# A change to a kernel

A Trainium2 kernel in raw Bass. Each change is traced through the code before it is run; then its result is given, and at the end why.

## The inputs

From the reference program:

~~~python
D_MODEL = 1024
BATCH = 1
SEQ = 256
DEPTH = 1
SB_HEADS = 8
SB_HEAD_DIM = 64
SB_WIDTH = SB_HEADS * SB_HEAD_DIM
SB_BLOCK = 128
GLA_HEADS = 4
GLA_DK = 64
GLA_DV = 128
GLA_KW = GLA_HEADS * GLA_DK
GLA_VW = GLA_HEADS * GLA_DV
GLA_RANK = 16
GLA_TAU = 16.0
GLA_CHUNK = 64
D_FF = 2816
CONV_WIDTH = 3
EPS = 1e-6
IN_SIZES = (SB_WIDTH, SB_WIDTH, SB_WIDTH,
            GLA_KW, GLA_KW, GLA_VW, GLA_VW,
            GLA_RANK,
            D_MODEL, D_MODEL)
IN_TOTAL = sum(IN_SIZES)
D_POOL = D_MODEL // 2
POOL_WINDOWS = (2, 4, 8, 16)
N_POOL_GROUPS = len(POOL_WINDOWS)
POOL_GROUP_DIM = D_POOL // N_POOL_GROUPS
V_HEAD_DIM = 64
N_HEADS = (D_MODEL // 2) // V_HEAD_DIM
D_ATTN = N_HEADS * V_HEAD_DIM
D_MIX = D_POOL + D_ATTN
QK_NOPE_DIM = 64
QK_ROPE_DIM = 32
QK_DIM = QK_NOPE_DIM + QK_ROPE_DIM
Q_LORA_RANK = D_MODEL // 4
KV_LORA_RANK = D_MODEL // 8
ROPE_THETA = 10000.0
Q_BLOCK = 128
D_IN_PROJ = D_POOL + Q_LORA_RANK + KV_LORA_RANK + QK_ROPE_DIM
N_EXPERTS = 32
def setup_inputs(seed=0):
    out = dict(first_inputs(seed))
    for name, value in second_inputs(seed + 1).items():
        if name != "x":
            out[name + "_2"] = value
    return out
def setup_inputs(seed=0):
    import zlib
    import numpy as np
    out = dict(_drawn_inputs(seed))
    spreads = {}
    factors = {'b_gate': 2.955, 'conv_b': 3.005, 'b_gate_up_2': 8.0, 'b_down_2': 8.0, 'b_router_2': 3.091}
    for name, (base, spread) in spreads.items():
        noise = np.random.default_rng([zlib.crc32(name.encode()), seed]).standard_normal(out[name].shape)
        drawn = base * np.exp(spread * noise) if base else spread * noise
        out[name] = __import__('jax').numpy.asarray(drawn.astype(out[name].dtype))
    for name, factor in factors.items():
        out[name] = (out[name] * factor).astype(out[name].dtype)
    return out
~~~

## The kernel

This version passes the check below. Parts that the changes do not touch are left out, as marked.

~~~python
from contextlib import ExitStack
import numpy as np
import concourse.bass as bass
from concourse import mybir
from concourse.alu_op_type import AluOpType as ALU
F32 = mybir.dt.float32
F32R = mybir.dt.float32r
I32 = mybir.dt.int32
U32 = mybir.dt.uint32
ACT = mybir.ActivationFunctionType
X = mybir.AxisListType.X
P = 128
# ... lines 13 to 15 left out
KT = D // P
# ... lines 17 to 25 left out
HALF = ROPE // 2
QL, KVL = 256, 128
E, TOPK, FE = 32, 4, 1024
SWIGLU_ALPHA, SWIGLU_LIMIT = 1.702, 7.0
SLOTS = 64
OVER = (T * TOPK) // (SLOTS + 1)
JOBS = E + OVER + 1
RING = 6
CW = 2048
GU, DN = 8, 4
# ... lines 36 to 42 stand in the diff
VEC_B = dict(b_alpha=0, gla_g=2, b_pool=6, pool_scale=10, g_q_a=14, g_kv_a=16, g_out_pool=17, g_out_attn=21,
             b_gate=25)
ROWS_A, ROWS_B = 128, 41
RESULTS = (
    [("vec", "dve")] + [(f"xT{b}{h}", "dve") for h in range(2) for b in range(2)] + [("vecb", "dve")]
    + [("sbq0", "act"), ("sbq1", "act"), ("sbk0", "act"), ("sbk1", "act"), ("sbv0", "dve"), ("sbv1", "dve")]
    + [(f"z{h}", "act") for h in range(4)] + [("gq", "dve"), ("gk", "dve")]
    + [(f"z{h}", "act") for h in range(4, 8)] + [("gv0", "dve"), ("gv1", "dve"), ("ga", "dve")]
    + [("gr0", "act"), ("gr1", "act"), ("al", "dve")]
    + [(f"c{h}", "dve") for h in range(4)] + [(f"gate{n}", "act") for n in range(4)]
# ... lines 53 to 76 left out
        self.order, self.s, self.banks, self.first, self.after = order, s, banks, first, after
# ... lines 78 to 141 left out
def load_vectors(g, queue, table, places, landed):
    for name, r0 in places.items():
        m = g.w["vectors"][name]
# ... lines 145 to 154 left out
def build(nc, w, out):
    with ExitStack() as ctx:
# ... lines 157 to 159 left out
            def new(name, shape, dtype=F32):
                return stack.enter_context(nc.sbuf_tensor(name, [P, *shape], dtype))
# ... lines 162 to 166 left out
        for phase in (t.vectors, t.mixer, t.branches, t.ffn, t.attention, t.entry, t.last_out, t.experts):
            with ExitStack() as stack:
                phase(into(stack))
        t.h_n = t.x_n
# ... lines 171 to 182 left out
            gpsimd_program(g, pool)
        @block.scalar
        def _(act):
            scalar_program(g, act)
        @block.vector
        def _(dve):
            vector_program(g, dve)
        @block.tensor
        def _(pe):
# ... lines 192 to 207 stand in the diff
    return (2 * q + part) % PLACES, (6 * q + PLACES + part) // PLACES + 1
def half_used(g, job, part, i):
    if part == PAIRS - 1 and i == 1:
        return g.s.gu_full, job * 2 + 2
    if part < PAIRS:
        return g.s.gu_used, job * (GU - 1) + (2 * part + i + 1)
    return g.s.d_used, job * DN + 2 * (part - PAIRS) + i + 1
def part_used(g, job, part):
    return half_used(g, job, part, 1)
def nth(m, o, per, add):
    return o * per + add if m is None else m * per + (o * per + add)
def chunk(g, n, shape):
    k, m = shape
    return g.t.ring[:, n % RING, 0:k * m].rearrange("p (k m) -> p k m", k=k)
def split_used(g, n):
    return (g.s.w_used, n // 2 + 1) if n % 2 == 0 else g.r1.filled(g.first[n][2])
def split_parts(g, n):
    hi, lo = g.t.w_hi[:, n % HI, :], g.t.ring_r[:, n % RING, :]
    return hi.rearrange("p (k m) -> p k m", k=4), lo.rearrange("p (k m) -> p k m", k=4)
def sync_program(g, sp):
    s, w, t = g.s, g.w, g.t
    def load(n, src, shape):
        sp.dma_start(chunk(g, n, shape), src).then_inc(s.landed[n % RING], 16)
    load_vectors(g, sp, t.vec_a, VEC_A, s.vec_in)
    sp.wait_ge(s.x_in[0], 16)
    for n, (src, shape, _) in enumerate(g.first):
        if n == 3:
            sp.wait_ge(s.vec_b_in, 16 * (len(VEC_B) + 1))
        if n >= RING + SPLIT:
            sp.wait_ge(*g.r1.filled(g.first[n - RING][2]))
        elif n >= RING:
            sp.wait_ge(*split_used(g, n - RING))
# ... lines 240 to 242 left out
    def load_ffn(i, kind, turns=0, i0=0):
        n = ffn_chunk(g, kind, i0)
        dst = t.ring[:, n % RING, :].rearrange("p (k m) -> p k m", k=2 if kind == "o" else KT)
# ... lines 246 to 249 left out
        sp.dma_start(dst, src).then_inc(s.landed[n % RING], 16)
    for i, kind in ((0, "a"), (0, "g"), (1, "a"), (0, "o"), (1, "g"), (2, "a")):
        n = ffn_chunk(g, kind, i)
        sp.wait_ge(*g.r1.filled(g.first[n - RING][2]))
        load_ffn(i, kind, 0, i)
    sp.wait_ge(s.ff_a, 1)
    load_ffn(1, "o", 0, 1)
    with sp.Fori(0, (FF_STEPS - 3) // 2) as m:
        for q in range(2):
            sp.wait_ge(s.ff_g, m * 2 + (q + 1))
            load_ffn(m * 2 + (q + 2), "g", m, q + 2)
            sp.wait_ge(s.ff_a, m * 2 + (q + 2))
            load_ffn(m * 2 + (q + 3), "a", m, q + 3)
            sp.wait_ge(s.ff_o, m * 2 + (q + 1))
            load_ffn(m * 2 + (q + 2), "o", m, q + 2)
    sp.wait_ge(s.ff_g, FF_STEPS - 2)
# ... lines 266 to 275 stand in the diff
        sp.dma_start(stage_place(g, place), part(e, k)).then_inc(s.staged[place], 16)
    former = [("o", 3), ("g", 2), ("a", 1), ("o", 2), ("g", 1), ("o", 1)]
    for n, (src, shape, _) in enumerate(g.second):
        if n < RING:
            kind, back = former[n]
            sp.wait_ge({"a": s.ff_a, "g": s.ff_g, "o": s.ff_o}[kind], FF_STEPS + 1 - back)
        else:
            sp.wait_ge(*g.r2.filled(g.second[n - RING][2]))
        load(g.n_second + n, src, shape)
        if n == RING - 1:
            load_stage(1, 2, 0)
    sp.wait_ge(*g.r2.filled("pm0"))
    load_part(0, 0)
    sp.wait_ge(*g.r2.drained("s7"))
    for q in range(4):
# ... lines 291 to 297 stand in the diff
    sp.wait_ge(*g.r2.filled("av1"))
# ... lines 299 to 305 stand in the diff
    def last_job(e):
        return sp.value_load(t.job_last[0:1, bass.ds(e, 1)], min_val=0, max_val=E + OVER - 1)
    def next_part(e, last, k):
        sp.wait_ge(*part_used(g, last, k))
        load_part(e, k)
    sp.wait_ge(s.routed, ROUTED["jobs"])
    last = last_job(0)
    for k in range(2):
        next_part(1, last, k)
    with sp.Fori(0, (STAGED - 2) // 2) as m:
        for q in range(2):
            for k in range(PARTS):
                if k < PLACES:
                    sp.wait_ge(s.in_place[k + PARTS - PLACES], m * 32 + 16 * (q + 2))
                else:
                    sp.wait_ge(s.in_place[k - PLACES], m * 32 + 16 * (q + 3))
# ... lines 322 to 328 stand in the diff
        sp.wait_ge(*part_used(g, last, k))
        if k in HALVED:
            for i in range(2):
                cols = slice(2 * D * i, 2 * D * i + 2 * D)
                sp.dma_start(pair_slot(g, k)[:, cols], part(E - 1, k)[:, cols]).then_inc(s.half_in[k, i], 16)
        else:
            load_part(E - 1, k)
    for k in HALVED:
        for i in range(2):
            sp.wait_ge(s.half_in[k, i], 16)
        sp.sem_inc(s.in_place[k], 16)
# ... lines 340 to 351 left out
def gpsimd_program(g, pool):
    s, t = g.s, g.t
    step = Steps(pool, s.pool_step)
    def triangle(ap, op, sign, fill, n=P):
        step(pool.affine_select(out=ap, in_=ap, compare_op=op, fill=fill, base=0, pattern=[[sign, n]],
                                channel_multiplier=-sign))
    step(pool.memset(t.ident[:], 0.0))
    triangle(t.ident[:], ALU.not_equal, 1, 1.0)
# ... lines 360 to 387 left out
    pool.tensor_tensor(t.w_router[:], t.w_router[:], spread(vec(t, "ffn_norm", 0, KT), E), ALU.mult).then_inc(s.gains, 1)
# ... lines 389 to 398 left out
    def ffn_lo(i, i0):
        slot = ffn_chunk(g, "g", i0) % RING
# ... lines 401 to 403 left out
        pool.tensor_tensor(t.ff_lo[:, 1, :], t.ring[:, slot, :], t.ff_hi[:, slot, :].bitcast(F32),
# ... lines 405 to 412 left out
    with pool.Fori(0, (FF_STEPS - 1) // 2) as m:
        ffn_lo(m * 2 + 1, 1)
        ffn_lo(m * 2 + 2, 2)
    slot = slot_use(g.n_second + 1)[0]
    pool.wait_ge(s.pa_rounded, 2)
    pool.tensor_tensor(t.ring_r[:, slot, entry_cols(1)], t.ring[:, slot, entry_cols(1)],
# ... lines 419 to 444 left out
    pool.sem_inc(s.consts2, 1)
# ... lines 446 to 473 left out
    for q in range(4):
        step(pool.iota(t.iota_i[32 * q:32 * q + 32, 0:1], pattern=[[0, 1]], base=0, channel_multiplier=1))
        step(pool.tensor_copy(t.before4[0:E, 32 * q:32 * q + 32], t.before[0:E, 0:E]))
        step(pool.tensor_tensor(t.upto4[0:E, 32 * q:32 * q + 32], t.before[0:E, 0:E], t.ident[0:E, 0:E], ALU.add))
# ... lines 478 to 486 left out
    for c in range(2):
        slot = slot_use(g.n_second + 9 + c)[0]
        pool.wait_ge(s.pa_rounded, ENTRY + c + 1)
        pool.tensor_tensor(t.ring_r[:, slot, :], t.ring[:, slot, :], t.pa_hi[:, c, :].bitcast(F32),
# ... lines 491 to 496 left out
    def put_in_place(last, k, place, landed):
        pool.wait_ge(s.staged[place], landed)
        for i in range(2):
            pool.wait_ge(*half_used(g, last, k, i))
            pool.sem_inc(s.turn_begun, 1)
            for q in (2 * i, 2 * i + 1):
                cols = slice(D * q, D * q + D)
                ins = pool.tensor_copy(pair_slot(g, k)[:, cols], stage_place(g, place)[:, cols])
        ins.then_inc(s.in_place[k], 16)
    last = last_job(0)
    for place in range(PLACES):
        put_in_place(last, 2 + place, place, 16)
    with pool.Fori(0, (STAGED - 2) // 2) as m:
        for q in range(2):
            last = last_job(m * 2 + (q + 1))
# ... lines 512 to 517 stand in the diff
    step = Steps(act, s.act_step)
    for b in range(NB):
        act.dma_start(t.h[:, b, :], w["x"][b * P:(b + 1) * P, :]).then_inc(s.x_in[b], 16)
    def square(name, sem, value, b=0, scratch=None):
        k = NORM_AT[name]
        act.wait_ge(sem, value)
        scratch = t.x_n[:, 0, :] if scratch is None else scratch
# ... lines 525 to 531 stand in the diff
                  allow_slow_non_contiguous=True).then_inc(s.pos_in, 16)
    act.dma_start(t.w_ga[:], w["w_in"][:, OFF_GA:OFF_GA + RANK].rearrange("(k p) n -> p k n", p=P)).then_inc(
        s.small_in, 16)
    act.dma_start(t.w_alpha[0:RANK, :], w["w_alpha_up"]).then_inc(s.small_in, 16)
    def take(r, name, dst, src, scale=1.0, fn=ACT.Copy):
        act.wait_ge(*r.filled(name))
        act.activation(dst, src, fn, scale=scale).then_inc(r.drained(name)[0], 1)
    def pair(r, name):
        return r.bank(name)[:].rearrange("p (k n) -> p k n", k=2)
    def w_hi(n):
# ... lines 542 to 545 left out
        act.activation(t.w_hi[:, n % HI, :], t.ring[:, n % RING, :], ACT.Copy).then_inc(s.w_rounded, 1)
# ... lines 547 to 551 left out
    for n in range(2):
        take(r1, f"sbq{n}", t.sb_q[:, 2 * n:2 * n + 2, :], pair(r1, f"sbq{n}"), scale=SB_D ** -0.5)
# ... lines 554 to 558 left out
    for n in range(2):
        take(r1, f"sbk{n}", t.sb_k[:, 2 * n:2 * n + 2, :], pair(r1, f"sbk{n}"))
# ... lines 561 to 563 left out
    act.activation(t.w_ga_hl[:, 0], t.w_ga[:], ACT.Copy).then_inc(s.w_ga_rounded, 1)
# ... lines 565 to 568 left out
        step(act.activation(dst, dst, ACT.Exp, scale=-1.0))
        act.activation(dst, dst, ACT.Ln, bias=1.0).then_inc(done, 1)
    for half in range(2):
# ... lines 572 to 578 left out
    for n in range(2):
        take(r1, f"gr{n}", t.gr[:, 2 * n:2 * n + 2, :], pair(r1, f"gr{n}"))
# ... lines 581 to 587 left out
    def gate(n):
        act.wait_ge(*r1.filled(f"gate{n}"))
        if n >= 4:
            for i in range(2):
                ins = act.activation(t.gates[:, 2 * n + i, :], pair(r1, f"gate{n}")[:, i, :], ACT.Sigmoid,
# ... lines 593 to 597 left out
        for i in range(2):
            ins = act.activation(t.gates[:, 2 * n + i, :], pair(r1, f"gate{n}")[:, i, :], ACT.Identity,
# ... lines 600 to 618 left out
    for n in range(2):
        act.wait_ge(*r1.filled(f"att{n}"))
        for q in range(2):
            rows = slice(CH * q, CH * q + CH)
            ins = act.activation(t.att[rows, 4 * n:4 * n + 4, rows],
                                 r1.bank(f"att{n}")[rows].rearrange("p (k n) -> p k n", k=4)[:, :, rows], ACT.Copy)
# ... lines 625 to 632 left out
    def o_high(n):
        pair_of = slice(2 * n, 2 * n + 2)
        act.wait_ge(*r1.drained(f"o{n}"))
        act.activation(t.o_hi[:, pair_of, :], t.o_sb[:, pair_of, :], ACT.Copy).then_inc(s.o_rounded, 1)
    def gla_high(n):
        pair_of = slice(2 * n, 2 * n + 2)
        act.wait_ge(*r1.drained(f"ogt{n}"))
        act.activation(t.gla_hi[:, pair_of, :], t.o_glaT[:, pair_of, :], ACT.Copy).then_inc(s.o_rounded, 1)
    def y_turned_high(f):
        act.wait_ge(s.y_ready, f + 1)
        act.activation(t.y_hi_T[:, f, :], t.y_T[:, f, :], ACT.Copy).then_inc(s.y_rounded, 1)
# ... lines 644 to 670 left out
    def ffn_hi(kind, turns, i0):
        n = ffn_chunk(g, kind, i0)
        act.wait_ge(s.landed[n % RING], turns * 16 + 16 * (n // RING + 1))
        act.activation(t.ff_hi[:, n % RING, :], t.ring[:, n % RING, :], ACT.Copy).then_inc(s.ff_hi_done, 1)
    def ffn_step(i, q, turns, i0):
# ... lines 676 to 683 left out
        act.activation(t.u_hi[:, q], t.ff_u[:, q], ACT.Copy).then_inc(s.u_hi_done, 1)
    def h_high(h):
        for b in range(NB):
            act.wait_ge(*r1.drained(f"hT{b}{h}"))
            act.activation(h_part(t.h_hi, b, h), h_part(t.h_nT, b, h), ACT.Copy).then_inc(s.h_rounded, 1)
# ... lines 689 to 696 left out
    with act.Fori(0, (FF_STEPS - 3) // 2) as m:
# ... lines 698 to 701 left out
    def entry_rounded(c):
        slot, value = slot_use(g.n_second + c)
        act.wait_ge(s.landed[slot], value)
        act.activation(entry_high(g, c)[:, entry_cols(c)], t.ring[:, slot, entry_cols(c)],
                       ACT.Copy).then_inc(s.pa_rounded, 1)
    def rows_rounded(b, h):
        rows, toks = slice(4 * h, 4 * h + 4), slice(b * P, b * P + P)
        act.wait_ge(*r2.drained(f"nT{b}{h}"))
        act.activation(t.h_n_hi[:, rows, toks], t.h_nT2[:, rows, toks], ACT.Copy).then_inc(s.h_rounded, 1)
# ... lines 711 to 727 left out
    for b in range(NB):
        act.activation(t.h[:, b, :], t.x_n[:, b, :], ACT.Copy,
# ... lines 730 to 734 left out
    for b in range(NB):
        for n in range(2):
# ... lines 737 to 739 left out
            step(act.activation(t.k_tok[:, b, hs, 0:NOPE], src[:, :, 0:NOPE], ACT.Copy))
            act.activation(t.v_tok[:, b, hs, :], src[:, :, NOPE:], ACT.Copy).then_inc(r2.drained("kv00")[0], 1)
    for n in range(4):
        take(r2, f"kT{n}", t.k_T[0:QK, 2 * n:2 * n + 2, :], pair(r2, f"kT{n}")[0:QK])
    act.wait_ge(s.gains, 4)
    for n in (1, 0):
        act.wait_ge(*r2.filled(f"pm{n}"))
        for i in range(2):
            f = 2 * n + i
            act.activation(t.y_pool[:, f, :], pair(r2, f"pm{n}")[:, i, :], ACT.Identity, bias=t.pool_b2[:, f:f + 1],
                           scale=t.pool_g2[:, f:f + 1]).then_inc(s.pool_y, 1)
        for i in range(2):
            f = 2 * n + i
            ins = act.activation(t.y_sq[:, f, :], pair(r2, f"pm{n}")[:, i, :], ACT.Square, bias=t.pool_b1[:, f:f + 1],
# ... lines 754 to 767 left out
    for c in range(2):
        slot, value = slot_use(g.n_second + 9 + c)
        act.wait_ge(s.landed[slot], value)
        act.activation(t.pa_hi[:, c, :], t.ring[:, slot, :], ACT.Copy).then_inc(s.pa_rounded, 1)
# ... lines 772 to 774 left out
    act.activation(t.bias_hl[:], t.bias_raw[:], ACT.Copy).then_inc(s.bias_hi, 1)
    act.wait_ge(*r2.filled("av1"))
    for k in (2, 3):
        act.activation(t.ya_hi[:, k, :], r2.bank("av1")[:, (k - 2) * T:(k - 1) * T], ACT.Copy,
                       scale=vec(t, "g_out_attn", k)).then_inc(s.ya_rounded_act, 1)
    act.activation(t.y_att[:, 1, :], r2.bank("av1")[:], ACT.Square).then_inc(s.ya_squared, 1)
    act.wait_ge(s.ya_split, 1)
    act.activation(t.y_att[:, 0, :], r2.bank("av0")[:], ACT.Square).then_inc(r2.drained("av0")[0], 1)
    for b in range(NB):
        take(r2, f"rT{b}0", t.h_T[:, 0:4, b * P:(b + 1) * P], r2.bank(f"rT{b}0")[:].rearrange("p (k n) -> p k n", k=4))
    square("moe", *r2.drained("pa10"))
    for b in range(NB):
# ... lines 787 to 793 stand in the diff
    act.preload_act_table(ACT.Sigmoid)
    act.wait_ge(s.pos_turned, 1)
    act.activation(t.pos_T[0:E, :], g.banks[4][0:E, 0:T], ACT.Copy).then_inc(s.pos_T_ready, 1)
    def y_high(m, o):
        act.wait_ge(s.mix_ready, nth(m, o, 2, 2))
        act.wait_ge(s.combined, nth(m, o, 2, 2))
        act.wait_ge(s.d_used, nth(m, o, DN, DN))
        act.activation(t.y_hi[:], g.banks[4][:], ACT.Copy, scale=t.slot_gate[:, 0:1]).then_inc(s.y_hi_ready, 1)
    def mix(m, o, bank):
        act.wait_ge(s.weights_turned, nth(m, o, 1, 1))
        act.wait_ge(s.combined, nth(m, o, 2, 2))
        act.activation(t.spread[:], bank[:, 0:T], ACT.Copy).then_inc(s.mix_ready, 1)
        act.activation(t.slot_gate[:], bank[:, T:T + 1], ACT.Copy).then_inc(s.mix_ready, 1)
# ... lines 807 to 811 left out
    def turned_act(m, o):
        act.wait_ge(s.act_turned, nth(m, o, 1, 1))
        for q in range(2):
            act.activation(t.act_T[:, 2 * q:2 * q + 2, :],
                           g.banks[7][:, 256 * q:256 * q + 256].rearrange("p (k n) -> p k n", k=2),
                           ACT.Copy).then_inc(s.act_T_ready, 1)
# ... lines 818 to 828 left out
    with act.Fori(0, early + 2) as m:
# ... lines 830 to 839 left out
    for c in range(2):
        act.wait_ge(s.end_gained, c + 1)
        act.activation(t.h[:, 1, 512 * c:512 * c + 512], t.bias_raw[:, 512 * c:512 * c + 512], ACT.Copy,
# ... lines 843 to 848 left out
def vector_program(g, dve):
    s, t, w, r1, r2 = g.s, g.t, g.w, g.r1, g.r2
    step = Steps(dve, s.dve_step)
# ... lines 852 to 881 left out
    bank, done = out_of(r1, "vec")
# ... lines 883 to 888 left out
        bank, done = out_of(r1, f"{prefix}{b}{h}")
        dve.tensor_tensor(dst[:, 4 * h:4 * h + 4, b * P:(b + 1) * P], bank[:].rearrange("p (k n) -> p k n", k=4),
                          spread(vec(t, gain, 4 * h, 4), P), ALU.mult).then_inc(done, 1)
    def split_lo(n):
        dve.wait_ge(s.w_rounded, n + 1)
        dve.tensor_tensor(t.ring_r[:, n % RING, :], t.ring[:, n % RING, :], t.w_hi[:, n % HI, :].bitcast(F32),
# ... lines 895 to 900 left out
    split_lo(0)
    x_whole = t.x_n[:].rearrange("p b (k n) -> p (b k) n", n=T)
    for h in range(2):
        for b in range(NB):
            turned("xT", x_whole, "norm_mix", b, h)
        dve.wait_ge(*r1.drained(f"xT1{h}"))
        dve.wait_ge(s.x_rounded, 2 * h + 2)
        ks = slice(4 * h, 4 * h + 4)
        dve.tensor_tensor(t.x_lo[:, ks, :], x_whole[:, ks, :], t.x_hi[:, ks, :].bitcast(F32),
# ... lines 910 to 917 stand in the diff
    dve.wait_ge(s.early_consts, 1)
    dve.wait_ge(s.pos_in, 16)
    step(dve.tensor_copy(t.pos_f[:], t.pos_i[:]))
    sin_arg, cos_arg = t.ang[:, 0], t.ang[:, 1]
    for b in range(NB):
        step(dve.tensor_scalar(sin_arg[:, b, :], t.inv_freq[:], t.pos_f[:, b:b + 1], None, ALU.mult))
    step(dve.tensor_scalar(t.turns[:], sin_arg, float(1 / (2 * np.pi)), None, ALU.mult))
    step(dve.tensor_copy(t.turns_i[:], t.turns[:]))
    step(dve.tensor_copy(t.turns[:], t.turns_i[:]))
# ... lines 927 to 932 left out
        step(dve.scalar_tensor_tensor(out=sin_arg, in0=t.turns[:], scalar=-part, in1=sin_arg, op0=ALU.mult,
                                      op1=ALU.add))
# ... lines 935 to 948 left out
        bank, done = out_of(r1, f"sbv{b}")
        dve.tensor_copy(t.sb_v[:, b, :], bank[:]).then_inc(done, 1)
    def two(r, name):
        bank, done = out_of(r, name)
# ... lines 953 to 957 left out
        step(dve.scalar_tensor_tensor(out=t.sb_s[:, hs, :], in0=t.z[:, hs, :], scalar=0.0, in1=t.sb_l[:, hs, :],
                                      op0=ALU.max, op1=ALU.add))
# ... lines 960 to 974 left out
    bank, done = two(r1, "gq")
    dve.tensor_scalar(t.g_q[:], bank, GLA_DK ** -0.5, None, ALU.mult).then_inc(done, 1)
    bank, done = two(r1, "gk")
# ... lines 978 to 982 left out
        bank, done = out_of(r1, f"gv{b}")
        dve.tensor_copy(t.g_v[:, b, :], bank[:]).then_inc(done, 1)
    split_lo(12)
    bank, done = out_of(r1, "ga")
    dve.tensor_copy(t.ga_T[0:RANK, :], bank[0:RANK, 0:T]).then_inc(done, 1)
    split_lo(13)
    bank, done = two(r1, "al")
# ... lines 990 to 1018 left out
        bank, done = two(r1, f"o{n}")
# ... lines 1020 to 1023 left out
        step(dve.scalar_tensor_tensor(out=t.gr[:, f, :], in0=t.gr[:, f, :], scalar=vec(t, "gla_g", f),
                                      in1=t.gr_e[:, f, :], op0=ALU.mult, op1=ALU.mult))
# ... lines 1026 to 1066 left out
    for n in range(2):
        bank, done = two(r1, f"ogt{n}")
        pair = slice(2 * n, 2 * n + 2)
        dve.tensor_tensor(t.o_glaT[:, pair, :], bank, t.gr[:, pair, :], ALU.mult).then_inc(done, 1)
# ... lines 1071 to 1081 left out
        bank, done = two(r1, f"y{f}")
# ... lines 1083 to 1097 left out
        bank, done = out_of(r1, f"wo{n}{b}")
        cols = slice(512 * n, 512 * n + 512)
        dve.tensor_tensor(t.h[:, b, cols], t.h[:, b, cols], bank[:], ALU.add).then_inc(done, 1)
    def ffn_lo(kind, i, i0):
        slot = ffn_chunk(g, kind, i0) % RING
# ... lines 1103 to 1105 left out
        dve.tensor_tensor(t.ff_lo[:, ffn_rest(kind, i0), :], t.ring[:, slot, :], t.ff_hi[:, slot, :].bitcast(F32),
# ... lines 1107 to 1127 left out
    for b in range(NB):
        dve.tensor_scalar(t.h_diag[:, b, :], t.ident[:], rstd("ffn", b), None, ALU.mult).then_inc(s.h_diag_ready, 1)
    bank, done = out_of(r1, "rb1")
# ... lines 1131 to 1134 left out
    def ffn(i, q, i0):
# ... lines 1136 to 1151 left out
        dve.sem_inc(s.ff_conv, 1)
# ... lines 1153 to 1164 left out
    with dve.Fori(0, (FF_STEPS - 3) // 2) as m:
# ... lines 1166 to 1177 left out
        bank, done = out_of(r2, f"nT{b}{h}")
        dve.tensor_tensor(t.h_nT2[:, 4 * h:4 * h + 4, b * P:(b + 1) * P], bank[:].rearrange("p (k n) -> p k n", k=4),
                          spread(t.gain2[:, 4 * h:4 * h + 4], P), ALU.mult).then_inc(done, 1)
    def entry_rest(c):
        slot = slot_use(g.n_second + c)[0]
        dve.wait_ge(s.pa_rounded, c + 1)
        dve.tensor_tensor(t.ring_r[:, slot, entry_cols(c)], t.ring[:, slot, entry_cols(c)],
# ... lines 1185 to 1209 left out
    for b in range(NB):
        dve.tensor_scalar(t.diag[:, b, :], t.ident[:], rstd("attn", b), None, ALU.mult).then_inc(s.diag_ready, 1)
# ... lines 1212 to 1227 left out
    bank, done = out_of(r2, "rb")
# ... lines 1229 to 1236 left out
        bank, done = two(r2, f"u{n}")
        dve.tensor_tensor(t.u_pad[:, 2 * n:2 * n + 2, 16:], bank,
                          t.token_scale[:].unsqueeze(1).to_broadcast([P, 2, T]), ALU.mult).then_inc(done, 1)
    bank, done = two(r2, "qlT")
    dve.tensor_tensor(t.ql_T[:], bank, spread(vec(t, "g_q_a", 0, 2), T), ALU.mult).then_inc(done, 1)
    bank, done = out_of(r2, "kvT")
# ... lines 1243 to 1262 left out
        bank, done = two(r2, f"qT{n}")
# ... lines 1264 to 1266 left out
        bank, done = out_of(r2, f"s{h}")
# ... lines 1268 to 1275 left out
    bank, done = out_of(r2, "pss")
# ... lines 1277 to 1279 left out
    dve.sem_inc(s.msq_ready, 1)
# ... lines 1281 to 1293 left out
        bank, done = out_of(r2, f"{name}{n}{b}")
# ... lines 1295 to 1305 left out
    bank = r2.bank("av0")
# ... lines 1307 to 1311 left out
    bank, done = out_of(r2, "av1")
# ... lines 1313 to 1324 left out
    dve.sem_inc(s.msq_ready, 1)
# ... lines 1326 to 1342 left out
        bank, done = out_of(r2, f"lg{b}")
# ... lines 1344 to 1357 left out
    bank, done = out_of(r2, "rk")
# ... lines 1359 to 1386 left out
    step(dve.scalar_tensor_tensor(out=t.over[0:E, :], in0=g.banks[5][0:E, 0:1], scalar=float(2 * SLOTS),
                                  in1=t.over[0:E, :], op0=ALU.is_gt, op1=ALU.add))
    dve.scalar_tensor_tensor(out=t.over[0:E, :], in0=g.banks[5][0:E, 0:1], scalar=float(3 * SLOTS),
                             in1=t.over[0:E, :], op0=ALU.is_gt, op1=ALU.add).then_inc(s.routed, 1)
    def take_x(m, o):
# ... lines 1392 to 1397 left out
        gain = spread(t.gain_x[:, bass.ds(half * 4, 4)], SLOTS)
# ... lines 1399 to 1403 left out
        dve.tensor_copy(t.h_half[:], t.h_n[:, :, bass.ds(other * 512, 512)]).then_inc(s.half_ready, 1)
    dve.wait_ge(s.gathered, 1)
    dve.tensor_tensor(t.x_T[:], g.banks[6][:].rearrange("p (k n) -> p k n", k=KT), spread(t.gain_x[:], SLOTS),
# ... lines 1407 to 1410 left out
    step(dve.scalar_tensor_tensor(out=t.job_sel[:], in0=t.iota_f[:], scalar=t.span[:, 1:2], in1=t.sel_tmp[:],
                                  op0=ALU.is_le, op1=ALU.mult))
# ... lines 1413 to 1466 left out
    dve.sem_inc(s.added, 4)
    next_job(None, 1)
    dve.wait_ge(s.h_ready, NB)
    dve.tensor_copy(t.h_half[:], t.h_n[:, :, 0:512]).then_inc(s.half_ready, 1)
    dve.wait_ge(s.gathered, 2)
    dve.tensor_tensor(t.x_part[:], g.banks[6][:, 0:4 * SLOTS].rearrange("p (k n) -> p k n", k=4),
                      spread(t.gain_x[:, 4:8], SLOTS), ALU.mult).then_inc(s.x_parted, 1)
# ... lines 1474 to 1499 left out
    with dve.Fori(0, early) as m:
# ... lines 1501 to 1506 left out
    bank = {at: g.banks[n] for at, n in LAST_BANK.items()}
# ... lines 1508 to 1527 left out
def tensor_program(g, pe):
# ... lines 1529 to 1534 left out
    def landed(n):
        slot, value = slot_use(n)
        pe.wait_ge(s.landed[slot], value)
    def halves(n, m):
        return [chunk(g, n + k // 4, (4, m))[:, k % 4, :] for k in range(KT)]
    def turn_quarter(r, name, src, b, h):
        bank = open_bank(r, f"{name}{b}{h}")
        for k in range(4):
            f = 4 * h + k
            ins = pe.transpose(bank[:, k * P:(k + 1) * P], src[:, b, f * P:(f + 1) * P], t.ident[:])
# ... lines 1545 to 1557 left out
        bank = open_bank(r, name)
# ... lines 1559 to 1564 left out
    def awake(n, bank):
        for _ in range(n):
            pe.matmul(banks[bank][:, 0:P], t.ident[:], t.ident[:], start=True, stop=True)
    pe.wait_ge(s.early_consts, 1)
    awake(6, 7)
    pe.wait_ge(s.vec_in, 16 * len(VEC_A))
    bank = open_bank(r1, "vec")
    pe.transpose(bank[:, 0:ROWS_A], t.vec_a[0:ROWS_A, :], t.ident[0:ROWS_A, 0:ROWS_A]).then_inc(s.filled, 1)
    awake(4, 7)
    for h in range(2):
        for b in range(NB):
            pe.wait_ge(s.x_n_ready, b + 1)
# ... lines 1577 to 1585 stand in the diff
        if part == 0:
            pe.wait_ge(s.w_rounded, n + half + 1)
        if part == 2:
            pe.wait_ge(s.w_split, n + half + 1)
        hi, lo = split_parts(g, n + half)
        return (hi, hi, lo)[part], (t.x_hi, t.x_lo, t.x_hi)[part]
    def split_T(names, n, order=WHOLE, ready=None):
        into = [open_bank(r1, name) for name in names]
        for half, part in order:
            if ready is not None:
# ... lines 1596 to 1608 left out
        for half, part in WHOLE:
# ... lines 1610 to 1629 left out
        bank = open_bank(r1, f"z{h}")
# ... lines 1631 to 1643 left out
    bank = open_bank(r1, "ga")
# ... lines 1645 to 1654 left out
        bank = open_bank(r1, f"c{h}")
        sp = t.sb_s[:, h, :]
# ... lines 1657 to 1661 left out
        bank = open_bank(r1, f"o{n}")
# ... lines 1663 to 1675 left out
    bank = open_bank(r1, "kend")
    for b in range(NB):
        for k in range(2):
            c0 = (2 * b + k) * P
            ins = pe.transpose(bank[:, c0:c0 + P], t.dec_e[:, k, b * P:(b + 1) * P], t.ident[:])
# ... lines 1681 to 1686 left out
        bank = open_bank(r1, f"att{n}")
# ... lines 1688 to 1696 left out
        bank = open_bank(r1, f"ds{n}")
# ... lines 1698 to 1709 left out
        bank = open_bank(r1, f"og{b}")
# ... lines 1711 to 1726 left out
        bank = open_bank(r1, f"y{f}") if q == 0 else r1.bank(f"y{f}")
# ... lines 1728 to 1743 left out
    for n in range(2):
        bank = open_bank(r1, f"ogt{n}")
        for h in (2 * n, 2 * n + 1):
            for b in range(NB):
                c0 = (h % 2) * T + b * P
                ins = pe.transpose(bank[:, c0:c0 + P], t.o_n[:, b, GLA_DV * h:GLA_DV * (h + 1)], t.ident[:])
# ... lines 1750 to 1756 left out
        for half, part in ((0, 0), (0, 1), (1, 0), (1, 1), (0, 2), (1, 2)):
# ... lines 1758 to 1788 left out
    def ffn_parts(kind, i, i0):
        slot = ffn_chunk(g, kind, i0) % RING
        pe.wait_ge(s.ff_lo_pool if kind == "g" else s.ff_lo_dve, ffn_made(kind, i)[1])
        kt = 2 if kind == "o" else KT
        return (t.ff_hi[:, slot, :].rearrange("p (k m) -> p k m", k=kt),
# ... lines 1794 to 1816 left out
    def ffn_out(i, i0, q, b, c):
        w_hi, w_lo = ffn_parts("o", i, i0)
        end = i0 == FF_STEPS - 1
        for k in range(2):
            for part, (ut, wt) in enumerate(((t.u_hi, w_hi), (t.u_hi, w_lo), (t.u_lo, w_hi))):
                last = end and k == 1 and part == 2
                ins = pe.matmul(banks[2 * b + c][:], ut[:, q, k, b * P:(b + 1) * P],
                                wt[:, k, 512 * c:512 * c + 512], start=False, stop=last,
                                skip_group_check=not last)
# ... lines 1826 to 1832 left out
    bank = open_bank(r1, "rb1")
# ... lines 1834 to 1838 left out
    with pe.Fori(0, (FF_STEPS - 1) // 2) as m:
# ... lines 1840 to 1856 left out
    def entry_parts(c):
        slot, cols = slot_use(n + c)[0], entry_cols(c)
        return [w[:, cols].rearrange("p (k m) -> p k m", k=4) for w in (entry_high(g, c), t.ring_r[:, slot, :])]
# ... lines 1860 to 1877 left out
    bank = open_bank(r2, "lat0")
# ... lines 1879 to 1883 left out
    bank = open_bank(r2, "lat1")
# ... lines 1885 to 1889 left out
    def u_block(bank, i, j, part, k0=0, k1=KT):
# ... lines 1891 to 1903 left out
    bank = open_bank(r2, "rb")
# ... lines 1905 to 1912 left out
    bank = open_bank(r2, "qlT")
    for k in range(2):
        for b in range(NB):
            ins = pe.transpose(bank[:, k * T + b * P:k * T + (b + 1) * P], t.lat_n[:, b, k * P:(k + 1) * P], t.ident[:])
    ins.then_inc(s.filled, 1)
    bank = open_bank(r2, "kvT")
    for b in range(NB):
        ins = pe.transpose(bank[:, b * P:(b + 1) * P], t.lat_n[:, b, QL:QL + KVL], t.ident[:])
# ... lines 1921 to 1939 left out
    def bias(m, o):
# ... lines 1941 to 1944 left out
        pe.sem_inc(s.turn_begun, 1)
# ... lines 1946 to 1952 left out
    def keep_awake(n):
        for _ in range(n):
            pe.matmul(banks[7][:, 0:T], t.ident[:], t.h_T[:, 0, :], start=True, stop=True)
    def turn_heads(prefix, src):
        for m in range(4):
            bank = open_bank(r2, f"{prefix}{m}")
            for h in (2 * m, 2 * m + 1):
                for b in range(NB):
                    c0 = (h % 2) * T + b * P
                    ins = pe.transpose(bank[0:QK, c0:c0 + P], src[b][:, h, :], t.ident[:])
# ... lines 1963 to 1971 left out
        bank = open_bank(r2, f"pm{m}")
# ... lines 1973 to 1977 left out
        bank = open_bank(r2, f"s{h}")
# ... lines 1979 to 1991 left out
    bank = open_bank(r2, "pss")
# ... lines 1993 to 2005 left out
    for h in range(MH):
        pe.wait_ge(s.prob_scaled, h + 1)
        bank = open_bank(r2, f"pt{h}")
        for k in range(3):
            ins = pe.transpose(bank[:, k * P:(k + 1) * P], t.score[:, h, k * P:(k + 1) * P], t.ident[:])
# ... lines 2011 to 2014 left out
        bank = open_bank(r2, f"av{n}")
# ... lines 2016 to 2024 left out
    def attended_out(c, b):
        bank, slot = open_bank(r2, f"pa{c}{b}"), slot_use(n + 9 + c)[0]
# ... lines 2027 to 2029 left out
        w_hi, w_lo = ([m[:, 512 * k:512 * k + 512] for k in range(4)] for m in (t.pa_hi[:, c, :], t.ring_r[:, slot, :]))
# ... lines 2031 to 2056 left out
        bank = open_bank(r2, f"lg{b}") if h == 0 else r2.bank(f"lg{b}")
# ... lines 2058 to 2071 left out
    keep_awake(3)
    pe.wait_ge(s.routed, ROUTED["mask"])
    bank = open_bank(r2, "rk")
    pe.matmul(bank[:, 0:E], t.before[:], t.mask[:, 0, :], start=True, stop=True)
    pe.matmul(bank[:, E:2 * E], t.ones[:], t.mask[:, 0, :], start=True, stop=False)
    pe.matmul(bank[:, E:2 * E], t.before[:], t.mask[:, 1, :], start=False, stop=True).then_inc(s.filled, 1)
    for b in range(NB):
        ins = pe.matmul(banks[5][0:E, 0:1], t.mask[:, b, :], t.ones[:, 0:1], start=(b == 0), stop=(b == 1))
    ins.then_inc(s.counted, 1)
# ... lines 2081 to 2087 stand in the diff
        ins.then_inc(s.gathered, 1)
    def gather(m, o):
        pe.wait_ge(s.picked, nth(m, o, 4, 2))
# ... lines 2091 to 2097 stand in the diff
        ins.then_inc(s.gathered, 1)
    def gate_up(m, o, e, pair):
        if pair == 0:
            pe.wait_ge(s.x_ready, nth(m, o, 2, 2))
        pe.wait_ge(s.in_place[pair], e * 16 + 16)
        last = pair == PAIRS - 1
        for i, n in ((0, 0), (1, 0), (0, 1), (1, 1)) if last else ((0, 0), (0, 1), (1, 0), (1, 1)):
            c = 2 * pair + i
            for half in range(2):
                rows, c0 = slice(SLOTS * half, SLOTS * half + SLOTS), FE * n + 512 * half
                ins = pe.matmul(banks[n][rows, :], t.x_T[:, c, :], job_slot(g, c)[:, c0:c0 + 512], start=False,
                                stop=(c == GU - 1), skip_group_check=True)
            if last and i == 1:
# ... lines 2111 to 2113 left out
    def gate_up_last(pair):
        for i in range(2):
            pe.wait_ge(s.half_in[pair, i], 16)
            c = 2 * pair + i
            for n in range(2):
                for half in range(2):
                    rows, c0 = slice(SLOTS * half, SLOTS * half + SLOTS), FE * n + 512 * half
                    ins = pe.matmul(banks[n][rows, :], t.x_T[:, c, :], job_slot(g, c)[:, c0:c0 + 512], start=False,
                                    stop=(c == GU - 1), skip_group_check=True)
                if c == GU - 1:
# ... lines 2124 to 2126 left out
    def turn_act(m, o):
# ... lines 2128 to 2130 left out
        for k in range(4):
            ins = pe.transpose(banks[7][:, k * P:(k + 1) * P], t.act[:, k:512:4], t.ident[:])
        ins.then_inc(s.act_turned, 1)
    def turn_weights(m, o, bank):
# ... lines 2135 to 2137 left out
        for b in range(NB):
            pe.transpose(bank[:, b * P:(b + 1) * P], t.mix_in[:, b, :], t.ident[:])
# ... lines 2140 to 2170 left out
    def rows_so_far(b, c):
        pe.matmul(banks[LAST_BANK[b, c]][:], t.ident[:], t.h[:, b, 512 * c:512 * c + 512], start=(b == 0), stop=False,
# ... lines 2173 to 2183 left out
    def down(m, o, e, final=False):
        if m is not None or o > 0:
            pe.wait_ge(s.y_ready_moe, nth(m, o, 1, 0))
        for c in range(DN):
            if c < 2:
                pe.wait_ge(s.act_T_ready, nth(m, o, 2, c + 1))
            if final and c >= 2:
                pe.wait_ge(s.half_in[PAIRS + 1, c - 2], 16)
            elif c % 2 == 0:
                pe.wait_ge(s.in_place[PAIRS + c // 2], e * 16 + 16)
            for i in range(2):
                k = 2 * (c % 2) + i
                for half in range(2):
                    rows, c0 = slice(SLOTS * half, SLOTS * half + SLOTS), D * i + 512 * half
                    ins = pe.matmul(banks[4][rows, :], t.act_T[:, k, SLOTS * (c // 2):SLOTS * (c // 2) + SLOTS],
                                    job_slot(g, GU + c)[:, c0:c0 + 512], start=(c == 0 and i == 0),
                                    stop=(c == DN - 1 and i == 1), skip_group_check=True)
            ins.then_inc(s.d_used, 1)
    pe.sem_inc(s.combined, 2)
# ... lines 2203 to 2209 left out
    gate_up(None, 0, 0, 0)
    bank = open_bank(r2, "gT")
    pe.wait_ge(s.routed, ROUTED["sel"])
    pe.matmul(banks[3][0:1, 0:JOBS], t.part32[0:E, :], t.job_sel[0:E, :], start=True, stop=True)
    pe.matmul(banks[3][0:1, 64:64 + E], t.span[0:E, 1:2], t.ident[0:E, 0:E], start=True,
              stop=True).then_inc(s.order_made, 1)
    pe.wait_ge(s.routed, ROUTED["gates"])
    for b in range(NB):
        ins = pe.transpose(banks[4][0:E, b * P:(b + 1) * P], t.pos_e[:, b, :], t.ident[:])
    ins.then_inc(s.pos_turned, 1)
    for b in range(NB):
        ins = pe.transpose(bank[0:E, b * P:(b + 1) * P], t.gate_e[:, b, :], t.ident[:])
    ins.then_inc(s.filled, 1)
    gate_up(None, 0, 0, 1)
# ... lines 2224 to 2232 left out
    gate_up(None, 0, 0, 2)
    pe.wait_ge(s.picked, 3 * NB)
    gather_one(KT // 2, KT // 2)
    gate_up(None, 0, 0, 3)
# ... lines 2237 to 2240 left out
    down(None, 0, 0)
    def job_turn(m, late=False):
        e = pe.value_load(t.job_expert[0:1, bass.ds(m + 1, 1)], min_val=0, max_val=E - 1)
        gate_up(m, 1, e, 0)
# ... lines 2245 to 2247 left out
        gate_up(m, 1, e, 1)
# ... lines 2249 to 2251 left out
        gate_up(m, 1, e, 2)
# ... lines 2253 to 2255 left out
        gate_up(m, 1, e, 3)
# ... lines 2257 to 2262 left out
        down(m, 1, e)
    def last_turn(m):
# ... lines 2265 to 2267 left out
        gate_up(m, 1, e, 0)
# ... lines 2269 to 2278 left out
        down(m, 1, e, final=True)
        rows_so_far(1, 1)
    early = pe.value_load(t.job_count[0:1, 0:1], min_val=E - 4, max_val=E + OVER - 4)
    with pe.Fori(0, early) as m:
# ... lines 2283 to 2287 left out
class Semaphores:
    def __init__(self, new):
# ... lines 2290 to 2393 left out
        self.turn_begun = new("turn_begun")
# ... lines 2395 to 2404 left out
        self.y_ready_moe = new("y_ready_moe")
        self.pos_turned = new("pos_turned")
        self.pos_T_ready = new("pos_T_ready")
        self.counted = new("counted")
        self.starts_made = new("starts_made")
        self.tables_made = new("tables_made")
        self.order_made = new("order_made")
        self.added = new("added")
        self.job_dve_step = new("job_dve_step")
# ... lines 2414 to 2419 stand in the diff
        self.base_made = new("base_made")
        self.base_added = new("base_added")
        self.stored = new("stored")
        self.landed = [new(f"landed{n}") for n in range(RING)]
class Buffers:
    def rounded(self, new):
        self.ring_r = new("ring_r", [RING, CW], F32R)
        self.x_lo = new("x_lo", [KT, T], F32R)
    def persistent(self, new):
        self.ring = new("ring", [RING, CW])
        self.x_n = new("x_n", [NB, D])
        self.h = new("h", [NB, D])
        self.ident = new("ident", [P])
        self.ones = new("ones", [P])
        self.before = new("before", [P])
# ... lines 2435 to 2450 left out
        self.iota_s = new("iota_s", [2 * SLOTS])
        self.job_last = new("job_last", [E], I32)
        self.bias_col = new("bias_col", [3 * SLOTS])
        self.gate_T = new("gate_T", [T])
        self.gain2 = new("gain2", [KT])
        self.gain_x = new("gain_x", [KT])
        self.pool_b1 = new("pool_b1", [4])
        self.pool_b2 = new("pool_b2", [4])
        self.pool_g2 = new("pool_g2", [4])
# ... lines 2460 to 2466 stand in the diff
        self.x_hi = new("x_hi", [KT, T], F32R)
        self.sb_q = new("sb_q", [4, T])
        self.sb_k = new("sb_k", [4, T])
        self.sb_v = new("sb_v", [NB, 512])
        self.z = new("z", [SB_H, 384])
        self.sb_l = new("sb_l", [SB_H, 384])
        self.tri = new("tri", [P])
        self.pos_i = new("pos_i", [NB], I32)
        self.pos_f = new("pos_f", [NB])
# ... lines 2476 to 2500 left out
        self.w_hi = new("w_hi", [HI, CW], F32R)
# ... lines 2502 to 2512 left out
    def ffn(self, new):
# ... lines 2514 to 2516 left out
        self.ff_hi = new("ff_hi", [RING, CW], F32R)
        self.ff_lo = new("ff_lo", [3, CW], F32R)
# ... lines 2519 to 2578 left out
    def entry(self, new):
        self.h_n_lo = new("h_n_lo", [KT, T], F32R)
        new("under_w_u_hi", [18880])
        self.w_u_hi = new("w_u_hi", [CW], F32R)
        new("under_h_n_hi", [4768])
        self.h_n_hi = new("h_n_hi", [KT, T], F32R)
    def last_out(self, new):
        new("under_rope_q", [4096])
        self.pa_hi = new("pa_hi", [2, CW], F32R)
        new("under_y_sq", [12736])
        self.ya_lo = new("ya_lo", [4, T], F32R)
    def experts(self, new):
        self.ring_b = new("ring_b", [GU + DN - RING, CW])
# ... lines 2592 to 2594 left out
        self.stage = new("stage", [PLACES - 1, 2 * CW])
# ... lines 2596 to 2611 left out
        self.stage_b = new("stage_b", [2 * CW])
VECTORS = dict(norm_mix="norm_mix_g", norm_ffn="norm_ffn_g", attn_norm="g_attn_norm_2", ffn_norm="g_ffn_norm_2",
# ... lines 2614 to 2616 left out
INPUTS = (
    "x norm_mix_g w_in b_gate w_alpha_up b_alpha gla_norm_g w_branch_sb w_branch_gla w_out norm_ffn_g w_ffn_in conv_w "
    "conv_b w_ffn_out norm_final_g positions_2 g_attn_norm_2 w_in_2 w_pool_2 b_pool_2 pool_scale_2 g_q_a_2 w_q_b_2 "
    "g_kv_a_2 w_kv_b_2 g_out_pool_2 g_out_attn_2 w_out_2 g_ffn_norm_2 w_router_2 b_router_2 w_gate_up_2 b_gate_up_2 "
    "w_down_2 b_down_2 g_final_2"
).split()
def views(aps):
# ... lines 2624 to 2627 left out
    w["vectors"] = {key: w[name] if len(w[name].shape) == 2 else w[name].rearrange("(a n) -> a n", a=1)
# ... lines 2629 to 2643 left out
~~~

## The check

Each version is built for the chip and then run in the instruction-level simulator with its race detector on. The run must end, and the outputs must be finite and agree with the reference within bounds. A version can fail by a data race, a semaphore race, a deadlock, NaN or inf, wrong values, a read of memory that it has not written, or a refusal by the build. The simulator fills memory that was never written with NaN and refuses most reads of bytes that still belong to an earlier tile. The race detector takes semaphore waits and drains, with what follows from them, as order. Queue order serves between TensorE's matmuls and transposes, except in the row-tile case below; on another engine it does not order a compute instruction's write after an earlier compute instruction's read, whatever the distance. It also counts as data races, when nothing orders them, two engines on one PSUM bank and 32-partition quadrant, reads included; two matmuls from different row tiles of one tiling mode into one bank and quadrant; and two Pool instructions in which different Q7 cores both read or both write the same 16 partitions, the cores being counted from each operand's start partition. A wait on an engine's compute instruction covers its earlier compute instructions. Most reads of SBUF or PSUM bytes last written under another tensor's name are refused, padding included.

## Change 1, to the kernel above

~~~diff
--- before.py
+++ after.py
@@ -36,7 +36,8 @@
 PAIRS = GU // 2
 PARTS = PAIRS + DN // 2
 PLACES = 4
-STAGED = E - 6
+STAGED = E - 14
+STAGED_USES = 16 * (PLACES + (STAGED - 2) * PARTS) // PLACES
 SPLIT = 28
 HI = 3
 VEC_A = dict(norm_mix=0, norm_ffn=8, attn_norm=16, ffn_norm=24, conv_w=32, conv_b=98, norm_end=120)
@@ -192,16 +193,23 @@
             tensor_program(g, pe)
 def slot_use(n):
     return n % RING, 16 * (n // RING + 1)
+def slot_home(g, slot):
+    if slot < 4 or slot in (GU, GU + 1):
+        return g.t.ring, slot if slot < 4 else slot - 4
+    return g.t.ring_b, slot - 4 if slot < GU else slot - 6
 def job_slot(g, slot):
-    return g.t.ring[:, slot, :] if slot < RING else g.t.ring_b[:, slot - RING, :]
+    ring, n = slot_home(g, slot)
+    return ring[:, n, :]
 def pair_slot(g, pair):
-    n, ring = (2 * pair, g.t.ring) if 2 * pair < RING else (2 * pair - RING, g.t.ring_b)
+    ring, n = slot_home(g, 2 * pair)
     return ring[:, n:n + 2, :].rearrange("p c n -> p (c n)")
 ENTRY = 4
 def entry_high(g, c):
     return g.t.w_u_hi[:] if c == 3 else g.t.ff_hi[:, (1, 2, 5)[c], :]
 def entry_cols(c):
     return slice(0, 4 * 416 if c < 2 else CW)
+def quad_slot(g, quad):
+    return (g.t.ring if quad == 0 else g.t.ring_b)[:, 0:4, :].rearrange("p c n -> p (c n)")
 def stage_place(g, place):
     return g.t.stage[:, place - 1, :] if place > 0 else g.t.stage_b[:]
 def staged_at(q, part):
@@ -266,10 +274,15 @@
     load_ffn(FF_STEPS - 1, "g", 0, FF_STEPS - 1)
     sp.wait_ge(s.ff_o, FF_STEPS - 2)
     load_ffn(FF_STEPS - 1, "o", 0, FF_STEPS - 1)
-    gate_up = w["w_gate_up_2"].rearrange("e (c p i) n -> e c p (i n)", p=P, i=2)
+    gate_up = w["w_gate_up_2"].rearrange("e (c p i) n -> e c p (i n)", p=P, i=4)
     down = w["w_down_2"].rearrange("e (h p i) n -> e h p (i n)", h=2, p=P)
     def part(e, k):
-        return gate_up[e, k] if k < PAIRS else down[e, k - PAIRS]
+        if k >= PAIRS:
+            return down[e, k - PAIRS]
+        half = 2 * CW * (k % 2)
+        return gate_up[e, k // 2][:, half:half + 2 * CW]
+    def load_quad(e, quad):
+        sp.dma_start(quad_slot(g, quad), gate_up[e, quad]).then_inc(s.staged[0] if quad else s.quad_in, 16)
     def load_part(e, k):
         sp.dma_start(pair_slot(g, k), part(e, k)).then_inc(s.in_place[k], 16)
     def load_stage(e, k, place):
@@ -291,7 +304,7 @@
         sp.dma_start(t.bias_raw[32 * q:32 * q + 32, :],
                      w["b_gate_up_2"][:, FE * (q // 2):FE * (q // 2) + FE]).then_inc(s.bias_in, 16)
     sp.dma_start(t.b_down[0:E, :], w["b_down_2"]).then_inc(s.b_down_in, 16)
-    load_part(0, 3)
+    load_part(0, 2)
     load_part(0, 5)
     sp.wait_ge(*g.r2.filled("pp11"))
     load_part(0, 1)
@@ -299,7 +312,7 @@
     load_stage(1, 3, 1)
     sp.wait_ge(s.msq_ready, NORM_AT["mla"] + 1)
     sp.wait_ge(*g.r2.filled("pa11"))
-    load_part(0, 2)
+    load_part(0, 3)
     load_part(0, 4)
     load_stage(1, 4, 2)
     load_stage(1, 5, 3)
@@ -322,7 +335,10 @@
                 load_stage(m * 2 + (q + 2), k, staged_at(q, k)[0])
     with sp.Fori(STAGED - 1, E - 2) as m:
         last = last_job(m)
-        for k in range(PARTS):
+        for quad in range(2):
+            sp.wait_ge(*part_used(g, last, 2 * quad + 1))
+            load_quad(m + 1, quad)
+        for k in range(PAIRS, PARTS):
             next_part(m + 1, last, k)
     last = last_job(E - 2)
     for k in range(PARTS):
@@ -512,6 +528,12 @@
             for k in range(PARTS):
                 place, landed = staged_at(q, k)
                 put_in_place(last, k, place, m * 48 + 16 * landed)
+    with pool.Fori(0, E - 1 - STAGED) as m:
+        for quad in range(2):
+            pool.wait_ge(*((s.staged[0], m * 16 + (STAGED_USES + 16)) if quad else (s.quad_in, m * 16 + 16)))
+            pool.sem_inc(s.turn_begun, 1)
+            for pair in (2 * quad, 2 * quad + 1):
+                pool.sem_inc(s.in_place[pair], 16)
     rsqrt("end2")
 def scalar_program(g, act):
     s, t, w, r1, r2 = g.s, g.t, g.w, g.r1, g.r2
@@ -525,7 +547,7 @@
         act.activation(scratch, t.h[:, b, :], ACT.Square, accum_out=t.msq[:, k, b:b + 1]).then_inc(s.act_msq, 1)
     act.preload_act_table_set("natural_log_exp_and_others")
     load_vectors(g, act, t.vec_b, VEC_B, s.vec_b_in)
-    act.dma_start(t.vec_c[0:PAIRS, :], w["vectors"]["ffn_norm"].rearrange("a (k n) -> (a k) n", k=PAIRS)).then_inc(
+    act.dma_start(t.vec_c[0:2, :], w["vectors"]["ffn_norm"].rearrange("a (k n) -> (a k) n", k=2)).then_inc(
         s.vec_b_in, 16)
     square("mix", s.x_in[0], 16)
     act.dma_start(t.pos_i[:], w["positions"].rearrange("(b p) -> p b", p=P),
@@ -787,7 +809,8 @@
         take(r2, f"rT{b}1", t.h_T[:, 4:8, b * P:(b + 1) * P], r2.bank(f"rT{b}1")[:].rearrange("p (k n) -> p k n", k=4))
     act.wait_ge(s.rstd_ready, NORM_AT["moe"] + 1)
     for b in range(NB):
-        act.activation(t.h_n[:, b, :], t.h[:, b, :], ACT.Copy,
+        act.activation(t.h_n[:, b, :].rearrange("p (c i q) -> p c i q", c=2, i=4),
+                       t.h[:, b, :].rearrange("p (c q i) -> p c i q", c=2, i=4), ACT.Copy,
                        scale=t.rstd[:, NORM_AT["moe"], b:b + 1]).then_inc(s.h_ready, 1)
     act.wait_ge(s.routed, ROUTED["top"])
     act.activation(t.top_e[:], t.top_e[:], ACT.Exp).then_inc(s.top_exp, 1)
@@ -910,8 +933,8 @@
                           ALU.subtract).then_inc(s.x_split, 1)
     split_lo(1)
     bank, done = out_of(r1, "vecb")
-    step(dve.tensor_copy(t.gain_x[:].rearrange("p (c i) -> p i c", i=2),
-                         bank[:, P:P + KT].rearrange("p (i c) -> p i c", i=2)))
+    step(dve.tensor_copy(t.gain_x[:].rearrange("p (c i) -> p i c", i=4),
+                         bank[:, P:P + KT].rearrange("p (i c) -> p i c", i=4)))
     dve.tensor_copy(t.vec_T[:, ROWS_A:], bank[:, 0:ROWS_B]).then_inc(done, 1)
     split_lo(2)
     split_lo(3)
@@ -1577,9 +1600,8 @@
             turn_quarter(r1, "xT", t.x_n, b, h)
     pe.wait_ge(s.vec_b_in, 16 * (len(VEC_B) + 1))
     bank = open_bank(r1, "vecb")
-    for i in range(2):
-        pe.transpose(bank[:, P + PAIRS * i:P + PAIRS * i + PAIRS], t.vec_c[0:PAIRS, i:2 * P:2],
-                     t.ident[0:PAIRS, 0:PAIRS])
+    for i in range(4):
+        pe.transpose(bank[:, P + 2 * i:P + 2 * i + 2], t.vec_c[0:2, i:4 * P:4], t.ident[0:2, 0:2])
     pe.transpose(bank[:, 0:ROWS_B], t.vec_b[0:ROWS_B, :], t.ident[0:ROWS_B, 0:ROWS_B]).then_inc(s.filled, 1)
     WHOLE = ((0, 0), (0, 1), (0, 2), (1, 0), (1, 1), (1, 2))
     def split_inputs(n, half, part):
@@ -2081,7 +2103,7 @@
     keep_awake(1)
     def gather_one(f0, n):
         for f in range(f0, f0 + n):
-            k_rows = slice(2 * P * (f // 2) + f % 2, 2 * P * (f // 2) + 2 * P, 2)
+            k_rows = slice(P * f, P * f + P)
             for b in range(NB):
                 ins = pe.matmul(banks[6][:, (f - f0) * SLOTS:(f - f0 + 1) * SLOTS], t.h_n[:, b, k_rows],
                                 t.picks[:, b, 0:SLOTS], start=(b == 0), stop=(b == 1))
@@ -2091,7 +2113,7 @@
         pe.wait_ge(s.half_ready, nth(m, o, 1, 0))
         pe.wait_ge(s.x_parted, nth(m, o, 1, 0))
         for f in range(KT // 2):
-            k_rows = slice(2 * P * (f // 2) + f % 2, 2 * P * (f // 2) + 2 * P, 2)
+            k_rows = slice(P * f, P * f + P)
             for b in range(NB):
                 ins = pe.matmul(banks[6][:, f * P:(f + 1) * P], t.h_half[:, b, k_rows], t.picks[:, b, :],
                                 start=(b == 0), stop=(b == 1))
@@ -2414,6 +2436,7 @@
         self.out_ready = new("out_ready")
         self.staged = [new(f"staged{n}") for n in range(PLACES)]
         self.half_in = {(k, i): new(f"half_in{k}{i}") for k in HALVED for i in range(2)}
+        self.quad_in = new("quad_in")
         self.in_place = [new(f"in_place{n}") for n in range(PARTS)]
         self.out_ready_act = new("out_ready_act")
         self.end_gained = new("end_gained")
@@ -2460,7 +2483,8 @@
     def vectors(self, new):
         self.vec_a = new("vec_a", [P])
         self.vec_b = new("vec_b", [P])
-        self.vec_c = new("vec_c", [2 * P])
+        new("under_sb_s", [12928])
+        self.vec_c = new("vec_c", [4 * P])
     def mixer(self, new):
         self.w_ga_hl = new("w_ga_hl", [2, KT, RANK], F32R)
         self.ga_T = new("ga_T", [T])
~~~

### Trace

**Step 1, the hunks.**
- Constants: `STAGED` becomes 18 (was 26). `STAGED_USES` is new.
- Slots: `slot_home` remaps slots 4 to 9. `quad_slot` is new.
- `gate_up` view: `i=4`. `part` cuts half a quad. `load_quad` increments `staged[0]` or `quad_in`.
- First loads: parts 2 and 3 swap positions.
- SP late loop: two quad loads, then parts 4 and 5.
- Pool: a new loop relays the quads to `in_place[0..3]`.
- Activation: `vec_c` becomes 2 rows of 512. `h_n` is written permuted.
- Vector: the `gain_x` permutation uses `i=4`.
- TensorE: four `vec_c` transposes; `k_rows` is contiguous in both gathers.
- `quad_in` semaphore; `vec_c` is moved above a pad and widened.

**Step 2, slot map.** With GU=8 and DN=4, slots 0-3 are ring 0-3 and slots 4-7 are ring_b 0-3 (`slot - 4`). Slots 8,9 are ring 4,5, and slots 10,11 are ring_b 4,5 (`slot - 6`). `ring_b` has `GU + DN - RING` = 6 places, so there is no overrun and no duplicate. `pair_slot` gives pairs 0..5 as ring 0:2, ring 2:4, ring_b 0:2, ring_b 2:4, ring 4:6, ring_b 4:6. `quad_slot` covers ring 0:4 (pairs 0,1) and ring_b 0:4 (pairs 2,3), which agrees.

**Step 3, do the first loads hit bytes that are still in use?** The old `load_part(0, 3)` wrote ring_b 0:2; the new `load_part(0, 2)` at that point writes ring_b 0:2. Part 5 stays at ring_b 4:6, and parts 0 and 1 stay. After `pa11`, the old parts 2 and 4 wrote ring 4:6 and ring_b 2:4; the new parts 3 and 4 write ring_b 2:4 and ring 4:6. The byte sets after each group of waits are identical. TensorE waits on `in_place[pair]` separately for each pair, so arrival order is free.

**Step 4, weight rows against x columns.** The view `(c p i)` with i=4 gives c=2, p=128 and rows of 4*2048=8192 elements. Part k takes quad k//2, columns 4096*(k%2) onward, so chunk c' = 4*quad+i holds feature 512*quad+4p+i at partition p. Part 3, for example, is quad 1, i=2,3, in slots 6 and 7. That is right.

`h_n` column c*512+i*128+q receives h column c*512+4q+i, since the input is `"p (c q i) -> p c i q"`. Gather f=4c+i reads columns 128f..128f+127, and output partition q is feature 512c+4q+i. They match. For later jobs `h_half` takes 512 columns at a time, which is one c, and `P * f` for f=0..3 stays in it. Both sides of the activation are [P,2,4,128]: partition plus three free dims, a legal shape.

**Step 5, gain.** `vec_c` row k holds 512 gains. The transpose of columns `i:4 * P:4` gives [128,2] at bank columns 128+2i, value 512k+4p+i. `gain_x` view `(c i) -> i c` puts it at 4c+i. The columns end at 136, inside the bank. The operands are [2,128] with a 2x2 identity, which is legal. Four transposes of two columns fill exactly the 8 read as `P:P + KT`. Half h of `gain_x` is `half * 4`, still one c. The DMA count on `vec_b_in` stays `len(VEC_B) + 1`.

**Step 6, trips.** The staged SP loop has (18-2)//2=8 trips: m=0 loads experts 2,3, m=4 loads 10,11 and m=7 loads 16,17. Pool copies the same experts. The late loop m=17..29 loads experts 18..30, 13 trips; the pool loop has 32-1-18=13 trips. Expert 31 takes the final path. No expert is missed or doubled.

**Step 7, staged counts.** The prologue makes one load per place, then 8*12=96 more: 100 in all, 25 per place, 400. `STAGED_USES` = 16*(4+16*6)//4 = 400. Pool's last wait on place 0 is q=1, k=2: landed (6+4+2)//4+1=4, and m=7 gives 336+64=400. The first quad wait is 416, a middle one (m=6) 512, the last (m=12) 608. Increments reach exactly these.

**Step 8, can a quad's partial increments satisfy an older wait?** Quad 1 of expert 18 is issued after `part_used(g, last, 3)` for expert 17, that is `gu_full`. TensorE reached it after `in_place[2]` for 17, which Pool raised after its 400 wait. So the wait at 400 is past. Between trips, quad 1 of m+1 waits for `gu_full` of the former expert, which needs Pool's increment after its own wait. `quad_in` is ordered the same way through `gu_used`, job*7+4, covering pairs 0 and 1. No two DMAs share `staged[0]` or `quad_in` in flight.

**Step 9, data order.** Quad 0 overwrites ring 0:4 after chunks 0..3 of the last job were read; quad 1 overwrites ring_b 0:4 after chunk 7, and TensorE completes matmuls in issue order by the Trainium skill's TensorE page. Pool's copies for expert 17 precede those reads. Data landing leads to the Pool wait, then `pool.sem_inc(s.in_place[pair], 16)`, then the TensorE wait, an unbroken chain. The increments follow a satisfied DMA wait, so their being sequencer instructions hides nothing. `in_place[0]` counts 16 per expert: 18 experts (0..17) make 288, and expert 18 waits for 18*16+16=304, supplied by the first relay. Expert 30 reaches 496, expert 31 reaches 512 by DMA or `sp.sem_inc`, after TensorE used expert 30.

**Step 10, deadlock?** SP waits for the last job of m; TensorE in that job needs expert m's parts, issued a trip earlier. Within a trip quad 0, quad 1, part 4, part 5 follow TensorE's use order. Pool waits quad 0 then quad 1, in issue order. `rsqrt("end2")` now sits behind expert 30's quads, whose loads need only expert 29's job; expert 31 needs nothing more from Pool beforehand in the printed lines. No cycle. `turn_begun` gets extra increments; no printed line waits on it.

**Step 11, vec_c's new bytes.** Offset is 128+128+12928=13184 words, ending at 13696. The mixer tensors printed run: 512, x_hi to 2560, sb_q 3584, sb_k 4608, sb_v 5632, z 8704, sb_l 11776, tri 11904, then the position tensors. So `vec_c` clears x_hi, which is written early, and lands in a left-out stretch that the pad's name assigns to `sb_s`. The printed write of `t.sb_s` is on Vector and comes after `out_of(r1, "vecb")`, which follows TensorE's transposes. If the name is accurate the write is ordered. The left-out allocation lines decide the rest.

**Step 12, build rules.** One more semaphore against the 256 on the core, of which some are reserved; the total cannot be formed. Each quad moves 32 KiB contiguous per partition over 128 partitions, few descriptors. `gate_up[e, k // 2][:, half:...]` slices a register-indexed view only in a static dim.

**Step 13, weighing.** Mapping, layout, counts and ordering agree on all printed lines. The riskiest new access is the DMA of quad 1 into ring_b 0:4, closed by `sp.wait_ge(*part_used(g, last, 2 * quad + 1))`; the residual doubt is the overlay of `vec_c`. The forecast is a pass.

Verdict before the run: it passes the check (chance of passing: 82 in 100).

### Result

The version passed the check.

## Why change 1 passed

A near version failed with a semaphore race:

~~~text
SemaphoreRace: SP (I-373) increments semaphore 226:staged0 from 400 to 416 and is not ordered after Pool (I-978)'s wait for it >= 400, which can be met by SP (I-321) (incremented it to 400) and also by this update: on hardware the wait may pass after either.
~~~

From that version to this one:

~~~diff
--- before.py
+++ after.py
@@ -283,5 +283,5 @@
         return gate_up[e, k // 2][:, half:half + 2 * CW]
     def load_quad(e, quad):
-        sp.dma_start(quad_slot(g, quad), gate_up[e, quad]).then_inc(s.staged[quad], 16)
+        sp.dma_start(quad_slot(g, quad), gate_up[e, quad]).then_inc(s.staged[0] if quad else s.quad_in, 16)
     def load_part(e, k):
         sp.dma_start(pair_slot(g, k), part(e, k)).then_inc(s.in_place[k], 16)
@@ -531,5 +531,5 @@
     with pool.Fori(0, E - 1 - STAGED) as m:
         for quad in range(2):
-            pool.wait_ge(s.staged[quad], m * 16 + (STAGED_USES + 16))
+            pool.wait_ge(*((s.staged[0], m * 16 + (STAGED_USES + 16)) if quad else (s.quad_in, m * 16 + 16)))
             pool.sem_inc(s.turn_begun, 1)
             for pair in (2 * quad, 2 * quad + 1):
@@ -2437,4 +2437,5 @@
         self.staged = [new(f"staged{n}") for n in range(PLACES)]
         self.half_in = {(k, i): new(f"half_in{k}{i}") for k in HALVED for i in range(2)}
+        self.quad_in = new("quad_in")
         self.in_place = [new(f"in_place{n}") for n in range(PARTS)]
         self.out_ready_act = new("out_ready_act")
~~~

The tightest place is the reuse of `s.staged[0]` after the staged loop. Pool's last staged copy there is expert 17, part 2: m=7, q=1, k=2 gives place 0 and landed 4, so it waits for 7*48+64=400.

In the near version, quad 0 of expert 18 raised that same semaphore. Its guard was `sp.wait_ge(*part_used(g, last, 2 * quad + 1))` with quad 0, that is `gu_used` for pair 1. TensorE meets this after `in_place[0]` and `in_place[1]` of expert 17, and neither needs Pool to have passed its wait at 400 for part 2. The message says so: SP's update from 400 to 416 is not ordered after Pool's wait for >= 400. The rule is the checker's, taken from the message; which quad made the update follows from the code.

Here quad 0 raises `quad_in`, and only quad 1 raises `staged[0]`: `s.staged[0] if quad else s.quad_in`. Quad 1 waits for `gu_full` of the job that uses expert 17. That job needs `in_place[2]`, which `put_in_place` raises after `pool.wait_ge(s.staged[place], landed)` at 400. In later trips the chain runs through Pool's relay: each quad's wait precedes its `in_place` increments, which precede the matmuls that release the next load.

On a chip. No chip run of this version is shown, and a pass in the simulator leaves that open.

The trace in hindsight. The forecast was right. Step 8 decided it: it tied quad 1 to `gu_full`, hence to `in_place[2]` after the wait at 400, and quad 0 to `gu_used` at job*7+4. Step 7's counts hold on recount: 4+96=100 loads, 25 per place, 400, then `staged[0]` waits of 416, 512 and 608. Step 11 rested on left-out buffer lines and on the pad's name, and step 12 could not total the semaphores; the pass settles both for the check only. Step 13 named the data write of quad 1 as the riskiest access, while the near failure lay in the semaphore's reuse, which step 8 had already closed.

To carry over. When a later loop reuses a counting semaphore, check for its first increment that the wait guarding it also implies that the consumer has passed its last older wait on that semaphore, or that the increments which that wait counts have been made; a wait implying only that earlier parts were used is not enough.
